# A change to a kernel

A Trainium2 kernel in raw Bass. Each change is traced through the code before it is run; then its result is given, and at the end why.

## The inputs

From the reference program:

~~~python
D_MODEL = 1024
BATCH = 1
SEQ = 256
DEPTH = 2
GRID_W = 64
ROPE_THETA = 10000.0
NORM_EPS = 1e-6
Q_BLOCK = 128
GDN_HEADS = 4
GDN_DK = 128
GDN_DV = 128
GDN_CONV = 5
GDN_CHUNK = 64
DIFF_HEADS = 4
DIFF_DQK = 64
DIFF_DV = 2 * DIFF_DQK
GQA_HEADS = 8
GQA_KV = 2
GQA_DH = 64
N_BRANCH = 3
GDN_W = GDN_HEADS * GDN_DV
DIFF_W = DIFF_HEADS * DIFF_DV
GQA_W = GQA_HEADS * GQA_DH
GDN_QKV = GDN_HEADS * (2 * GDN_DK + GDN_DV)
IN_SIZES = (
    GDN_QKV,
    GDN_W,
    2 * GDN_HEADS,
    2 * GDN_HEADS,
    DIFF_HEADS * 2 * DIFF_DQK,
    DIFF_HEADS * 2 * DIFF_DQK,
    DIFF_W,
    GQA_HEADS * GQA_DH,
    GQA_KV * GQA_DH,
    GQA_KV * GQA_DH,
    N_BRANCH * D_MODEL,
)
IN_COLS = sum(IN_SIZES)
N_GROUPS = 4
EXPERTS_PER_GROUP = 8
N_EXPERTS = N_GROUPS * EXPERTS_PER_GROUP
TOPK = 2
EXPERT_FF = 512
MOE_BLOCK = 256
kernel_name = 'hybrid_gdn_diff_axialgqa_hiermoe_encoder'
~~~

The reference program's inputs, by name, type and shape:

~~~text
x: float32 [1, 256, 1024]
attn_norm_w: float32 [2, 1024]
w_in: float32 [2, 1024, 7440]
gdn_conv_w: float32 [2, 5, 1536]
gdn_a_log: float32 [2, 2, 4]
gdn_dt_bias: float32 [2, 2, 4]
gdn_norm_w: float32 [2, 128]
diff_lambda: float32 [2, 4, 64]
diff_norm_w: float32 [2, 128]
gqa_q_norm_w: float32 [2, 64]
gqa_k_norm_w: float32 [2, 64]
w_branch_a: float32 [2, 512, 1024]
w_branch_b: float32 [2, 512, 1024]
w_branch_c: float32 [2, 512, 1024]
w_out: float32 [2, 1024, 1024]
ffn_norm_w: float32 [2, 1024]
router_group_w: float32 [2, 1024, 4]
router_group_b: float32 [2, 4]
router_expert_w: float32 [2, 1024, 32]
router_expert_b: float32 [2, 32]
expert_w_gate: float32 [2, 32, 1024, 512]
expert_w_up: float32 [2, 32, 1024, 512]
expert_w_down: float32 [2, 32, 512, 1024]
final_norm_w: float32 [1024]
~~~

## The kernel

This version passes the check below. Parts that the changes do not touch are left out, as marked.

~~~python
import concourse.bass as bass
from concourse import mybir
from contextlib import ExitStack
import math
F32 = mybir.dt.float32
F32R = mybir.dt.float32r
BF16 = mybir.dt.bfloat16
I32 = mybir.dt.int32
ALU = mybir.AluOpType
ACT = mybir.ActivationFunctionType
AX = mybir.AxisListType
P = 128
D_MODEL = 1024
SEQ = 256
NT = SEQ // P
KC = D_MODEL // P
EPS = 1e-6
# ... lines 18 to 20 left out
N_EXPERTS = 32
# ... lines 22 to 24 left out
CAP = 32
ROUTER = 8 + 32
ROUNDS = SEQ // CAP
SETS = 3
JOBS = 48
# ... lines 30 to 33 left out
UNITS = 5
# ... lines 35 to 37 left out
U_OUT = 18
N_FIXED = 20
K_IDENT, K_ONES, K_UF, K_UB, K_SF, K_SB = (128 * n for n in range(6))
K_FIRST = 768
K_LEVEL = K_FIRST + 2 * 32
K_SAME = K_LEVEL + 2 * (LEVELS - 1) * 64
K_UNIT = K_SAME + HEADS
# ... lines 45 to 51 stand in the diff
K_ALL = K_INDEX + 1
def shape_constants():
    import numpy as np
    c = np.zeros((P, K_ALL), np.float32)
    r, j = np.arange(P)[:, None], np.arange(P)[None, :]
# ... lines 57 to 62 left out
    part, row = np.arange(P) // 32, np.arange(P) % 32
# ... lines 64 to 79 left out
    def rope(pos, dim):
        inv = np.float32(1.0) / np.power(np.float32(10000.0), np.arange(0, dim, 2, dtype=np.float32) / np.float32(dim))
        ang = pos.astype(np.float32)[:, None] * inv[None, :].astype(np.float32)
        cos, sin = np.cos(ang), np.sin(ang)
        return np.concatenate([cos, cos], 1), np.concatenate([-sin, sin], 1)
    pos = np.arange(SEQ)
    cd, sd = rope(pos, 64)
    cr, sr = rope(pos // 64, 32)
# ... lines 88 to 94 stand in the diff
        c[:, K_LAM + 2 * l + 1] = 1.0 - init
    c[:, K_THR:K_THR + ROUNDS] = CAP * np.arange(ROUNDS)
    c[:, K_THR] = -1
    c[:, K_HALF:K_HALF + 16] = -0.5
    c[:, K_INDEX] = np.arange(P)
    return c
def encoder_trunk(nc, x, attn_norm_w, w_in, gdn_conv_w, gdn_a_log, gdn_dt_bias, gdn_norm_w, diff_lambda, diff_norm_w,
# ... lines 102 to 119 left out
    xn = sb("xn", NT * D_MODEL)
    cst = sb("cst", K_ALL)
    arena = sb("arena", 16160)
    par = sb("par", 1320)
    small = sb("small", 768)
    nbi = sb("nbi", N_EXPERTS, I32)
    ps = [top.enter_context(nc.psum_tensor(f"ps{i}", [P, 512], F32)) for i in range(8)]
    def view(t, at, *dims):
        n = math.prod(dims)
        v = t[:, at:at + n]
        if len(dims) == 1:
            return v
        names = "abcd"[:len(dims)]
        return v.rearrange(f"p ({' '.join(names)}) -> p {' '.join(names)}", **dict(zip(names, dims)))
# ... lines 134 to 143 left out
    X = view(x_sb, 0, NT, D_MODEL)
# ... lines 145 to 159 left out
    rw = param(KC, 64)
    rb = param(ROUTER)
    wba = param(KC, 16)
    convrows = param(128)
    assert p_at[0] <= 1320
    s_at = [0]
    def tiny(*dims):
# ... lines 167 to 173 stand in the diff
    bar = tiny(NT, 16)
    gc, gtot, egc, kdec = tiny(16), tiny(16), tiny(16), tiny(16)
    lprod, lsum, lexp = tiny(2, 64), tiny(2), tiny(2)
    nlam, ndl = tiny(1), tiny(1)
    hss, hrs = tiny(16), tiny(16)
    qss, qrs = tiny(NT, HEADS), tiny(NT, HEADS)
    mx, nmx, rsum, rinv = tiny(2, 4), tiny(2, 4), tiny(2, 4), tiny(2, 4)
    rl = tiny(2, 2)
    yss, yrs = tiny(16), tiny(16)
    logit = tiny(NT, ROUTER)
# ... lines 184 to 193 left out
    assigned_bf = exact[:, 2 * P:2 * P + NT * N_EXPERTS].rearrange("p (t e) -> p t e", t=NT)
    hot = view(arena, 2880, 5, NT, N_EXPERTS)
    weight, posn, hotw, hot0, hot1 = (hot[:, n] for n in range(5))
    hots = hot[:, 3:5]
    pair_sum = view(arena, 3700, ROUTER)
# ... lines 199 to 205 stand in the diff
    dqT, dkT = view(arena, 0, HEADS, SEQ), view(arena, 1024, HEADS, SEQ)
    dv = view(arena, 2048, NT, 512)
    cqT = view(arena, 3072, HEADS, SEQ)
    ckT = view(arena, 4096, 2, SEQ)
    cv = view(arena, 4608, NT, 128)
    squares, gqa_tmp = view(arena, 6912, 2, 512), view(arena, 7936, 512)
# ... lines 212 to 246 left out
    mergedT_hi, mergedT_lo = rounded("merged_high", "hT", 0, KC, SEQ), rounded("merged_low", "arena", 0, KC, SEQ)
    o_w_hi = rounded("o_w_high", "arena", 2048, 3, 512)
    b_HT_lo = rounded("b_hT_low", "arena", 11008, KC, SEQ)
    b_w_hi = rounded("b_w_high", "arena", 13056, 6, 512)
    w_lo = [rounded(f"w_low{n}", "ring", n * 4096, 4096) for n in range(UNITS)]
# ... lines 252 to 255 left out
    sel = view(arena, 0, NT, CAP)
    selw = view(arena, 64, NT, 4, CAP)
# ... lines 258 to 262 left out
    junk = view(arena, 0, NT, D_MODEL)
# ... lines 264 to 272 left out
    def bcast(ap, shape):
        return ap.broadcast_to(shape)
# ... lines 275 to 279 left out
    def sem_again(name, old):
        names[name] = sem(old)
        return names[name]
    landed = [sem(f"unit_landed{n}") for n in range(UNITS)]
    used_at = {}
    (m_sel, m_gathered, m_rows, m_turned, m_xg, m_tw, m_selwT, m_gu, m_sg, m_hid, m_hid_turned, m_hidT, m_down, m_y,
     m_end, m_scattered, m_chain, m_jobs, m_jobs_turned) = (
# ... lines 287 to 291 left out
    m_land = [sem(f"expert_landed{n}") for n in range(3 * SETS + 2)]
# ... lines 293 to 299 left out
    def unit_landed(eng, l, u):
        eng.wait_ge(landed[u % UNITS], 16 * (l * units_of(u % UNITS) + u // UNITS + 1))
    def load_unit(sp, l, u):
        if u >= UNITS:
            sp.wait_ge(*used_at[u - UNITS])
# ... lines 305 to 322 left out
        sp.dma_start(dst, src).then_inc(landed[u % UNITS], 16)
# ... lines 324 to 374 left out
    def load_tenth(sp, l, half):
# ... lines 376 to 378 left out
        part = slice(4 * half, 4 * half + 4)
        sp.dma_start(dst[:, :, part], src[:, :, part]).then_inc(m_land[3 * SETS], 16)
    def load_eleventh(sp, l):
        w = expert_w_up.rearrange("l e (p c) f -> (l e) p c f", c=KC)
        src = w[bass.ds(l * N_EXPERTS + SETS, 1)].rearrange("o p c f -> o p c f")
        sp.dma_start(eleventh[:, :].rearrange("p (o c f) -> p o c f", o=1, c=KC), src).then_inc(m_land[3 * SETS + 1], 16)
    def chain(eng, s):
        count = [0]
        def link(ins):
            count[0] += 1
            ins.then_inc(s, 1)
            eng.wait_ge(s, count[0])
# ... lines 391 to 406 left out
    z_sq, z_asked, z_root, z_w, z_out, z_y = (sem("z_" + n) for n in ("squares", "root_asked", "root", "gain", "stored", "y"))
    s_x, s_ident, s_cst = (top.enter_context(nc.semaphore(n)) for n in ("x_landed", "identity_landed", "constants_landed"))
    m_x = sem("m_x_written")
    a_squares, a_asked, a_root, a_spread, a_turned, a_convt, a_gain, a_ht = (
        sem("a_" + n) for n in ("squares", "root_asked", "root", "root_spread", "turned", "columns_turned", "gain", "hT"))
    a_banks, spread = ps[4:8], ps[3][:, 0:SEQ]
    b_hh, b_hl, b_hlp, b_hi, b_lo, b_used = (sem("b_" + n) for n in ("hT_high", "hT_low", "hT_low_pool", "w_high", "w_low", "w_used"))
# ... lines 414 to 433 left out
    def x_ready(eng, l):
        if l == 0:
            eng.wait_ge(s_x, 16)
        else:
            eng.wait_ge(m_x, 4)
    def project_sync(sp, l):
        if l == 0:
            sp.dma_start(cst[:, 0:P], consts[:, 0:P]).then_inc(s_ident, 16)
            sp.dma_start(cst[:, K_HALF:K_ALL], consts[:, K_HALF:K_ALL]).then_inc(s_ident, 16)
            sp.dma_start(X, x.rearrange("b (t p) d -> p (b t) d", p=P)).then_inc(s_x, 16)
            load_early(sp, l)
            load_unit(sp, l, 0)
            sp.dma_start(cst[:, P:K_HALF], consts[:, P:K_HALF]).then_inc(s_cst, 16)
# ... lines 447 to 454 left out
    def project_tensor(pe, l):
# ... lines 456 to 479 left out
        for q, (u, c, cols) in enumerate(chunks_b):
# ... lines 481 to 486 left out
            w, w_low = high_b(q), w_lo[u % UNITS][:, c * 512:c * 512 + cols]
            for t in range(NT):
                bank, tok = ps[(2 * n + t) % 4][:, 0:cols], slice(t * P, (t + 1) * P)
# ... lines 490 to 509 left out
    def project_scalar(act, l):
        def squares_of(i):
# ... lines 512 to 515 left out
            act.activation(squares[:, i % 2, 0:n], ps[i % 4][:, 0:n], ACT.Square).then_inc(b_sq, 1)
        def heads_out(i):
# ... lines 518 to 521 left out
            act.activation(dst[:, :, t * P:(t + 1) * P],
                           ps[4 + i % 2][:, 0:nh * P].rearrange("p (j q) -> p j q", j=nh), ACT.Copy).then_inc(b_out, 1)
        def high(j):
            act.wait_ge(a_ht, j + 1)
            act.activation(HT_hi[:, 2 * j:2 * j + 2], HT[:, 2 * j:2 * j + 2], ACT.Copy).then_inc(b_hh, 1)
        def w_high(q):
# ... lines 528 to 532 left out
            act.activation(high_b(q), unit8(u)[:, c, 0:cols], ACT.Copy).then_inc(b_hi, 1)
        x_ready(act, l)
        act.activation(junk[:, 0], X[:, 0], ACT.Square, accum_out=ss[:, 0:1]).then_inc(a_squares, 1)
# ... lines 536 to 568 left out
    def project_vector(v, l):
        link = chain(v, b_chain)
# ... lines 571 to 636 left out
        def w_low(q):
# ... lines 638 to 705 left out
    for l in range(depth):
# ... lines 707 to 727 left out
        chunks = [(u, j) for u in streamed for j in range(8)]
# ... lines 729 to 739 left out
        tok = (qtok, ktok, vtok)
        used_at.update({U_GQ + g: (d_fill, filled("proj", g)) for g in range(3)})
        with nc.Block() as block:
# ... lines 743 to 747 left out
            def _(pe):
# ... lines 749 to 780 left out
                def fill(kind, g, w):
                    f = fills_at[kind, g, w]
                    bank = ps[6 + f % 2]
# ... lines 784 to 842 left out
            def _(act):
# ... lines 844 to 851 left out
                def exps(s):
# ... lines 853 to 855 left out
                    for m in range(2):
                        for t in range(NT):
                            ins = act.activation(probs[:, s % 2, m, t], ps[2 * (s % 2) + m][:, t * SEQ:(t + 1) * SEQ], ACT.Exp,
                                                 bias=nmx[:, s % 2, 2 * m + t:2 * m + t + 1], scale=SCALE,
                                                 accum_out=rsum[:, s % 2, 2 * m + t:2 * m + t + 1])
                    ins.then_inc(c_exp, 1)
                def empty(kind, g, w):
                    f = fills_at[kind, g, w]
                    act.wait_ge(d_fill, f + 1)
                    bank = ps[6 + f % 2]
# ... lines 866 to 1021 left out
        e_lt, e_y, e_ym, e_z, e_xa, e_chain = (sem("e_" + n) for n in ("lt", "y", "ym", "z", "updated", "chain"))
# ... lines 1023 to 1049 left out
        with nc.Block() as block:
# ... lines 1051 to 1060 left out
            def _(pe):
# ... lines 1062 to 1078 left out
                def dense(q):
                    c = q % 8
                    if q < 8:
                        pe.wait_ge(f_hl, c // 2 + 1)
                    if q == 0:
                        pe.wait_ge(e_d, 4)
                    if q == 8:
                        pe.wait_ge(f_zc, 2)
                    pe.wait_ge(f_lo, q + 1)
                    u, j = chunks[q]
                    for t in range(NT):
                        tok = slice(t * P, (t + 1) * P)
                        pe.matmul(dense_at[t][:, :], HT_hi[:, c, tok], high_of(q), start=(c == 0), stop=False)
                        pe.matmul(dense_at[t][:, :], HT_hi[:, c, tok], chunk(u, j, low=True), start=False, stop=False)
                        ins = pe.matmul(dense_at[t][:, :], HT_lo[:, c, tok], high_of(q), start=False, stop=(c == KC - 1))
                    ins.then_inc(f_used, 1)
# ... lines 1095 to 1208 left out
            def _(act):
# ... lines 1210 to 1271 left out
                for G in (0, 2):
                    act.wait_ge(e_t6, G + 1)
                    act.activation(DT[:, G], heads3(tbank[G]), ACT.Copy).then_inc(e_dt_act, 1)
# ... lines 1275 to 1277 left out
                act.activation(DTm[0:64, 0:8, 64:P], y_at[0][0:64, :].rearrange("p (m n) -> p m n", m=8), ACT.Copy, scale=-1.0).then_inc(e_dt_act, 1)
                early_high(12)
                for d in range(2):
                    act.wait_ge(e_s, d + 1)
                    act.activation(S1[:, d], heads3(sbank[d]), ACT.Copy).then_inc(e_sc, 1)
# ... lines 1283 to 1285 left out
            def _(pool):
                def early_low(q):
                    u, j = chunks[q]
                    pool.wait_ge(f_hi, q + 1)
                    pool.tensor_tensor(chunk(u, j, low=True), chunk(u, j), high_of(q).bitcast(F32), ALU.subtract).then_inc(f_lo, 1)
# ... lines 1291 to 1318 left out
            def _(v):
# ... lines 1320 to 1352 left out
                for n in range(1, LEVELS + 1):
# ... lines 1354 to 1370 left out
                    if n < LEVELS:
                        for d in range(2):
# ... lines 1373 to 1375 left out
                            v.tensor_tensor(x, x, z_at[d][:, 0:P].rearrange("p (m b s) -> p m b s", m=8, s=1 << n), ALU.subtract).then_inc(e_xa, 1)
# ... lines 1377 to 1402 left out
                for d in range(2):
# ... lines 1404 to 1407 left out
                    v.tensor_tensor(R2[:, d], vtok[:, t], R2[:, d], ALU.subtract).then_inc(e_r, 1)
# ... lines 1409 to 1418 left out
        with nc.Block() as block:
# ... lines 1420 to 1428 left out
            def _(pe):
# ... lines 1430 to 1435 left out
                def product(u):
                    for j in range(8):
                        q = ended[u] - 7 + j
                        if u in U_BRANCH:
# ... lines 1440 to 1442 left out
                            if j == 4 and u != U_BRANCH[0]:
                                pe.wait_ge(f_m, 4 * U_BRANCH.index(u))
# ... lines 1445 to 1455 left out
                        for t in range(NT):
                            tok = slice(t * P, (t + 1) * P)
                            w, w_low = high_of(q), chunk(u, j, low=True)
# ... lines 1459 to 1484 left out
            def _(act):
# ... lines 1486 to 1501 left out
                def squares():
                    act.activation(ysq_a, oa.rearrange("p t h e -> p (t h e)"), ACT.Square).then_inc(f_sq, 1)
# ... lines 1504 to 1510 left out
                for q, (u, j) in enumerate(chunks):
# ... lines 1512 to 1517 left out
                    if q > first:
                        act.activation(high_of(q), chunk(u, j), ACT.Copy).then_inc(f_hi, 1)
# ... lines 1520 to 1522 left out
                for c in range(3):
                    act.activation(o_w_hi[:, c], unit8(U_OUT)[:, c], ACT.Copy).then_inc(f_hi, 1)
                act.wait_ge(f_t, 4)
                for q in range(2):
                    act.activation(mergedT_hi[:, 2 * q:2 * q + 2].rearrange("p c t -> p (c t)"), ps[q][:, :], ACT.Copy).then_inc(f_yh, 1)
            @block.vector
            def _(v):
                link = chain(v, f_chain)
                ask, got = root_asker(v, f_asked, f_root)
                def low(y):
                    n = ORDER.index(y)
                    v.wait_ge(f_yh, n + 1)
                    for j in range(2):
                        part = slice(2 * j, 2 * j + 2)
# ... lines 1537 to 1544 left out
                def norm_b():
                    got()
                    v.tensor_tensor(yb.rearrange("p t (h e) -> p (t h) e", h=HEADS), yb.rearrange("p t (h e) -> p (t h) e", h=HEADS),
                                    bcast(yrs[:, 0:8].unsqueeze(2), [P, 8, DH]), ALU.mult).then_inc(f_yn, 1)
# ... lines 1549 to 1552 left out
                def norm_a():
                    got()
                    v.tensor_tensor(oa.rearrange("p t h e -> p (t h) e"), oa.rearrange("p t h e -> p (t h) e"),
                                    bcast(yrs[:, 8:16].unsqueeze(2), [P, 8, DH]), ALU.mult).then_inc(f_on, 1)
# ... lines 1557 to 1561 left out
                def merge(k, n):
                    v.wait_ge(f_used, ended[U_BRANCH[k]] + 1 - (4 if n == 0 else 0))
                    for t in range(NT):
# ... lines 1565 to 1569 left out
                        else:
                            link(v.tensor_tensor(sig[:, i % 4], ps[2 * n + t][:, :], sig[:, i % 4], ALU.mult))
                            v.tensor_tensor(dst, dst, sig[:, i % 4], ALU.add).then_inc(f_m, 1)
# ... lines 1573 to 1579 left out
                for q, (u, j) in enumerate(chunks):
                    if q < first:
                        continue
                    if q > first:
                        v.wait_ge(f_hi, q + 1)
                        v.tensor_tensor(chunk(u, j, low=True), chunk(u, j), high_of(q).bitcast(F32), ALU.subtract).then_inc(f_lo, 1)
                    for f, *args in follows.get(q, []):
                        f(*args)
                for c in range(3):
                    v.wait_ge(f_hi, len(chunks) + c + 1)
                    v.tensor_tensor(w_lo[U_OUT % UNITS][:, c * 512:(c + 1) * 512], unit8(U_OUT)[:, c], o_w_hi[:, c].bitcast(F32),
                                    ALU.subtract).then_inc(f_lo, 1)
                v.wait_ge(f_yh, 4)
                v.tensor_tensor(mergedT_lo[:, 0:2].rearrange("p c t -> p (c t)"), ps[0][:, :],
                                mergedT_hi[:, 0:2].rearrange("p c t -> p (c t)").bitcast(F32), ALU.subtract).then_inc(f_yl, 1)
# ... lines 1595 to 1599 left out
        h_t, h_mh, h_ml, h_hi, h_lo, h_used, h_x, h_sq, h_xt, h_xt_act, h_xt_dve, h_xn, h_chain = (
            sem_again("h_" + n, "e_" + old) for n, old in (
                ("turned", "gc"), ("merged_high", "gc_copied"), ("merged_low", "gc_rows"), ("w_high", "kk"), ("w_low", "diff"), ("w_used", "exp"),
                ("residual", "masked"), ("squares", "lt"), ("x_turned", "y"), ("xT_act", "ym"), ("xT_dve", "z"), ("xn", "updated"), ("chain", "chain")))
        h_asked, h_root, h_gain = (sem_again("h_" + n, "e_" + old) for n, old in (("root_asked", "u"), ("root", "v"), ("router_gain", "kd")))
        used_at.update({U_OUT + n: (h_used, KC * (n + 1)) for n in range(2)})
        chunks = [(U_OUT + n, c) for n in range(2) for c in range(KC)]
        h_r, h_rt, h_rs, h_gm, h_ge, h_e1, h_ev, h_a, h_pos, h_nb = (
            sem_again("h_" + n, "e_" + old) for n, old in (
                ("router", "s"), ("router_copied", "s_copied"), ("router_turned", "ks"), ("group_max", "r"), ("group_exp", "o"), ("pair", "small"),
                ("pair_exp", "qk_masked"), ("assigned", "inverse_turned"), ("pos", "dt"), ("jobs_counted", "jobs")))
        def x_half(n):
            return X[:, :, n * 512:(n + 1) * 512]
# ... lines 1613 to 1626 stand in the diff
            for i in range(apart):
                for k in range(SETS):
                    of_expert(i, k)
            with eng.Fori(apart, N_EXPERTS // SETS) as i:
                for k in range(SETS):
                    of_expert(i, k)
            for k in range(N_EXPERTS % SETS):
                of_expert(N_EXPERTS // SETS, k)
            eng.free_register(J)
        with nc.Block() as block:
            @block.sync
            def _(sp):
# ... lines 1639 to 1646 left out
                sp.wait_ge(h_used, 2 * KC)
# ... lines 1648 to 1651 left out
                sp.wait_ge(h_nb, 1)
# ... lines 1653 to 1675 left out
                if l + 1 == depth:
                    sp.dma_start(fw, final_norm_w.rearrange("(o d) -> o d", o=1).broadcast_to([P, D_MODEL])).then_inc(z_w, 16)
# ... lines 1678 to 1695 left out
                    sp.wait_ge(z_out, 16 * NT)
            @block.tensor
            def _(pe):
                def turn_x(n):
# ... lines 1700 to 1715 stand in the diff
                    for c in range(4, KC):
                        for t in range(NT):
                            ins = pe.transpose(ps[c // 2][:, (c % 2) * SEQ + t * P:(c % 2) * SEQ + (t + 1) * P],
# ... lines 1719 to 1724 stand in the diff
                    if c >= 2:
# ... lines 1726 to 1749 stand in the diff
                    residual(q)
                pe.wait_ge(h_a, 1)
                pe.matmul(ps[5][:, 0:32], strict_bf, assigned_bf[:, 0], start=True, stop=True)
                pe.matmul(ps[5][:, 32:64], strict_bf, assigned_bf[:, 1], start=True, stop=False)
# ... lines 1754 to 1768 left out
                def scatter():
                    for t in range(NT):
                        for q in range(4):
                            part = slice(32 * q, 32 * q + 32)
# ... lines 1773 to 1775 left out
                def job(J, i, k, r):
# ... lines 1777 to 1780 left out
                    for u in range(2):
                        from_spare = k == 0 and isinstance(i, int) and i == 1
                        if from_spare:
                            pe.wait_ge(m_land[3 * SETS + u], (32, 16)[u])
                        elif k == 0:
                            pe.wait_ge(m_land[u], max(i * 16, 16) if isinstance(i, int) else pe.snap(i * 16))
# ... lines 1787 to 1799 left out
                    for c in range(4):
                        for g in range(4):
                            part = slice(32 * g, 32 * g + 32)
# ... lines 1803 to 1815 left out
                                            start=(c == 0), stop=(c == 3))
                    ins.then_inc(m_down, 1)
                pe.wait_ge(h_xn, NT)
                gather(1)
# ... lines 1820 to 1839 stand in the diff
                    if q == 5:
                        for n in (2, 3):
                            act.wait_ge(h_t, n - 1)
                            act.activation(mergedT_hi[:, 2 * n:2 * n + 2].rearrange("p c t -> p (c t)"), ps[n][:, :], ACT.Copy).then_inc(h_mh, 1)
                    if c == 0:
                        unit_landed(act, l, u)
# ... lines 1846 to 1857 stand in the diff
                    act.activation(XN[:, t].rearrange("p (c f) -> p c f", c=KC), X[:, t].rearrange("p (f c) -> p c f", c=KC), ACT.Copy,
                                   scale=rstd[:, t:t + 1]).then_inc(h_xn, 1)
                act.wait_ge(h_gm, 1)
                for t in range(NT):
                    ins = act.activation(gexp[:, t], logit[:, t, 0:4], ACT.Exp, bias=ngm[:, t:t + 1], accum_out=gsum[:, t:t + 1])
# ... lines 1863 to 1865 left out
                def job(J, i, k, r):
# ... lines 1867 to 1869 left out
                    act.activation(hidT.rearrange("p c s -> p (c s)"), bank_c[:, 0:P], ACT.Copy).then_inc(m_hidT, 1)
                    act.wait_ge(m_down, J)
                    act.activation(ymoe, bank_d[:, 0:256], ACT.Copy).then_inc(m_y, 1)
                act.wait_ge(h_nb, 1)
                jobs(act, job)
                act.wait_ge(m_scattered, 1)
                for q in (0, 2):
                    act.activation(X[:, :, q * 256:(q + 1) * 256], ps[q][:, :].rearrange("p (t n) -> p t n", t=NT), ACT.Copy).then_inc(m_x, 1)
                if l + 1 < depth:
                    project_scalar(act, l + 1)
                else:
                    act.wait_ge(m_x, 4)
                    act.activation(fin[:, 0], X[:, 0], ACT.Square, accum_out=ss[:, 0:1]).then_inc(z_sq, 1)
# ... lines 1883 to 1894 stand in the diff
                    v.tensor_tensor(mergedT_lo[:, 2 * n:2 * n + 2].rearrange("p c t -> p (c t)"), ps[n][:, :],
                                    mergedT_hi[:, 2 * n:2 * n + 2].rearrange("p c t -> p (c t)").bitcast(F32), ALU.subtract).then_inc(h_ml, 1)
                merged_low(1)
                for t in range(NT):
                    dst = merged[:, t, 512:D_MODEL]
                    link(v.tensor_tensor(sig[:, 2 + t], ps[2 + t][:, :], sig[:, 2 + t], ALU.mult))
                    v.tensor_tensor(dst, dst, sig[:, 2 + t], ALU.add).then_inc(f_m, 1)
                for q, (u, c) in enumerate(chunks):
# ... lines 1903 to 1907 left out
                            merged_low(n)
                    v.wait_ge(h_hi, q - 2)
                    v.tensor_tensor(w_lo[u % UNITS][:, c * 512:(c + 1) * 512], unit8(u)[:, c], o_w_hi[:, q % 3].bitcast(F32),
                                    ALU.subtract).then_inc(h_lo, 1)
# ... lines 1912 to 1929 stand in the diff
                link(ins)
                v.tensor_scalar(ngm, gmax8[:, :, 0], -1.0, None, ALU.mult).then_inc(h_gm, 1)
                for t in range(NT):
                    ins = v.max_index(idx3[:, t], gmax8[:, t], logit[:, t, 0:8])
                link(ins)
                link(v.tensor_tensor(gother, bcast(cst[:, K_IOTA:K_IOTA + N_GROUPS].unsqueeze(1), [P, NT, N_GROUPS]),
                                     bcast(idx3[:, :, 0:1], [P, NT, N_GROUPS]), ALU.not_equal))
                link(v.scalar_tensor_tensor(emask.rearrange("p t (g e) -> p t g e", g=N_GROUPS), bcast(gother.unsqueeze(3), [P, NT, N_GROUPS, PER_GROUP]),
                                            -1e30, logit[:, :, 8:ROUTER].rearrange("p t (g e) -> p t g e", g=N_GROUPS), ALU.mult, ALU.add))
# ... lines 1939 to 1941 left out
                v.tensor_tensor(e1, etop[:, :, 1], etop[:, :, 0], ALU.subtract).then_inc(h_e1, 1)
# ... lines 1943 to 1945 left out
                for k in range(2):
                    ins = v.tensor_tensor(hots[:, k], bcast(cst[:, K_IOTA:K_IOTA + N_EXPERTS].unsqueeze(1), [P, NT, N_EXPERTS]),
                                          bcast(idx3[:, :, k:k + 1], [P, NT, N_EXPERTS]), ALU.is_equal)
                link(ins)
# ... lines 1950 to 1956 stand in the diff
                    v.tensor_copy(rows, bank_a[:, 0:256]).then_inc(m_rows, 1)
                def gained(J):
                    v.wait_ge(m_turned, J)
                    v.tensor_tensor(xg.rearrange("p (g h) s -> p h g s", h=2), bank_a[:, 256:512].rearrange("p (h g s) -> p h g s", h=2, g=4),
                                    bcast(g_ffn.rearrange("p (g h) -> p h g", h=2).unsqueeze(3), [P, 2, 4, CAP]),
# ... lines 1962 to 1968 stand in the diff
                link(v.tensor_reduce(nbf[:, :], over, AX.X, ALU.add))
                v.tensor_copy(nbi[:, :], nbf[:, :]).then_inc(h_nb, 1)
# ... lines 1971 to 1985 stand in the diff
                link(v.reciprocal(gprob, gsum))
                link(v.reciprocal(esum, esum))
                link(v.tensor_tensor(w01[:, :, 0], gprob, esum, ALU.mult))
                link(v.tensor_tensor(w01[:, :, 1], w01[:, :, 0], e1, ALU.mult))
                for t in range(NT):
                    ins = v.tensor_scalar(hotw[:, t], hot0[:, t], w01[:, t, 0:1], None, ALU.mult)
                link(ins)
                for t in range(NT):
# ... lines 1994 to 2004 stand in the diff
                    select(e_next, r_next)
                    rows_out(v.snap(J + 1))
                    v.wait_ge(m_sg, J)
                    v.tensor_tensor(hid.rearrange("p (c f) -> p f c", c=4), bank_b[:, P:2 * P].rearrange("p (f c) -> p f c", c=4),
# ... lines 2009 to 2011 left out
                    v.tensor_copy(selwT.rearrange("p t q -> p (t q)"), bank_c[:, 256:512]).then_inc(m_selwT, 1)
# ... lines 2013 to 2016 left out
                for q in (1, 3):
                    v.tensor_copy(X[:, :, q * 256:(q + 1) * 256], ps[q][:, :].rearrange("p (t n) -> p t n", t=NT)).then_inc(m_x, 1)
                if l + 1 < depth:
                    project_vector(v, l + 1)
                else:
                    v.wait_ge(m_x, 4)
                    v.tensor_tensor_reduce(fin[:, 1], X[:, 1], X[:, 1], 1.0, 0.0, ALU.mult, ALU.add, accum_out=ss[:, 1:2]).then_inc(z_sq, 1)
                    v.wait_ge(z_sq, NT)
                    v.tensor_scalar(rstd, ss, 1.0 / D_MODEL, EPS, ALU.mult, ALU.add).then_inc(z_asked, 1)
                    v.wait_ge(z_root, 1)
                    v.wait_ge(z_w, 16)
                    for t in range(NT):
                        v.scalar_tensor_tensor(fin[:, t], X[:, t], rstd[:, t:t + 1], fw, ALU.mult, ALU.mult).then_inc(z_y, 1)
            @block.gpsimd
            def _(pool):
                pool.tensor_tensor(rw, rw, bcast(g_router.unsqueeze(2), [P, KC, 64]), ALU.mult).then_inc(h_gain, 1)
                pool.tensor_tensor(pair_sum, ident[:, 0:ROUTER], ident[:, 64:64 + ROUTER], ALU.add).then_inc(h_gain, 1)
# ... lines 2034 to 2067 left out
~~~

## The check

Each version is built for the chip and then run in the instruction-level simulator with its race detector on. The run must end, and the outputs must be finite and agree with the reference within bounds. A version can fail by a data race, a semaphore race, a deadlock, NaN or inf, wrong values, a read of memory that it has not written, or a refusal by the build. The simulator fills memory that was never written with NaN and refuses most reads of bytes that still belong to an earlier tile.

## Change 1, to the kernel above

~~~diff
--- before.py
+++ after.py
@@ -45,7 +45,7 @@
 K_COSD = K_UNIT + 32
 K_SIND, K_COSG, K_SING = K_COSD + 128, K_COSD + 256, K_COSD + 384
 K_IOTA = K_COSD + 512
-K_LAM = K_IOTA + SEQ
+K_LAM = K_IOTA + SEQ + 1
 K_THR = K_LAM + 4
 K_HALF = K_THR + 8
 K_INDEX = K_HALF + 16
@@ -88,7 +88,7 @@
     cc, sc = rope(pos % 64, 32)
     for at, t in ((K_COSD, cd), (K_SIND, sd), (K_COSG, np.concatenate([cr, cc], 1)), (K_SING, np.concatenate([sr, sc], 1))):
         c[:, at:at + 128] = t.reshape(NT, P, 64).transpose(1, 0, 2).reshape(P, 128)
-    c[:, K_IOTA:K_IOTA + SEQ] = np.arange(SEQ)
+    c[:, K_IOTA:K_IOTA + SEQ + 1] = np.arange(SEQ + 1)
     for l in range(2):
         init = 0.8 - 0.6 * math.exp(-0.3 * l)
         c[:, K_LAM + 2 * l] = init
@@ -167,7 +167,7 @@
         v = view(small, s_at[0], *dims)
         s_at[0] += math.prod(dims)
         return v
-    ss, rstd = tiny(NT), tiny(NT)
+    ss, rstd, ss_late = tiny(NT), tiny(NT), tiny(NT)
     beta, gg = tiny(2, NT, HEADS), tiny(2, NT, HEADS)
     sp_a, sp_b = tiny(2, NT, HEADS), tiny(2, NT, HEADS)
     aexp = tiny(8)
@@ -199,7 +199,7 @@
     XT, routed = view(xn, 0, KC, SEQ), view(arena, 2048, SEQ)
     nbf = view(arena, 3296, N_EXPERTS)
     over = view(arena, 3328, N_EXPERTS, 8)
-    jend, jstart = view(arena, 3584, N_EXPERTS), view(arena, 3616, N_EXPERTS)
+    jend = view(arena, 3584, N_EXPERTS)
     jf = view(arena, 3648, 2)
     jcmp = view(arena, 3652, 2, N_EXPERTS)
     jobtab = top.enter_context(nc.sbuf_tensor("jobtab", [P, 2 * JOBS], I32))[:, :].rearrange("p (a j) -> p a j", a=2)
@@ -1613,14 +1613,18 @@
         bank_a, bank_b, bank_c, bank_d = ps[4:8]
         wd = [expert_slot(3 * k + 2).rearrange("p (c n) -> p c n", c=4) for k in range(SETS)]
         h_kept = sem_again("h_residual_kept", "e_x_spread")
+        h_first = sem_again("h_first_tokens", "e_x_spread_vector")
+        h_rt_dve = sem_again("h_router_copied_vector", "e_blocks_vector")
         def gate_up(k):
             pair = ring[:, 3 * k * 4096:(3 * k + 2) * 4096] if k < 2 else view(arena, 3872, 8192)
             return pair.rearrange("p (u c g f) -> p u c g f", u=2, c=KC, g=4)
-        def jobs(eng, body, apart=0):
+        def count_of(eng, e):
+            return eng.value_load(nbi[0:1, bass.ds(e, 1)], min_val=1, max_val=ROUNDS)
+        def jobs(eng, body, apart=0, first_count=None):
             J = eng.alloc_register(f"jobs{l}")
             eng.reg_mov(J, 1)
             def of_expert(i, k):
-                n = eng.value_load(nbi[0:1, bass.ds(i * SETS + k, 1)], min_val=1, max_val=ROUNDS)
+                n = first_count if first_count is not None and isinstance(i, int) and (i, k) == (0, 0) else count_of(eng, i * SETS + k)
                 with eng.Fori(0, n) as r:
                     body(eng.snap(J), i, k, r)
                     eng.reg_add(J, J, 1)
@@ -1700,16 +1704,16 @@
                     for t in range(NT):
                         pe.wait_ge(h_x, 2 * n + t + 1)
                         for c in range(4):
-                            ins = pe.transpose(ps[2 * n + c // 2][:, (c % 2) * SEQ + t * P:(c % 2) * SEQ + (t + 1) * P],
+                            ins = pe.transpose(ps[2 * t + c // 2][:, (c % 2) * P:(c % 2 + 1) * P],
                                                X[:, t, n * 512 + c * P:n * 512 + (c + 1) * P], ident)
-                            if t == NT - 1 and c % 2:
+                            if c % 2:
                                 ins.then_inc(h_xt, 1)
-                def router(n):
-                    pe.wait_ge(h_xt_act, n + 1)
-                    pe.wait_ge(h_xt_dve, n + 1)
+                def router(n, t):
+                    pe.wait_ge(h_xt_act, NT * n + t + 1)
+                    pe.wait_ge(h_xt_dve, NT * n + t + 1)
                     for c in range(4 * n, 4 * n + 4):
                         part = slice(64 * (c % 2), 64 * (c % 2) + 64)
-                        ins = pe.matmul(ps[4][part, 0:SEQ], rw[:, c], XT[:, c], start=(c < 2), stop=(c >= KC - 2))
+                        ins = pe.matmul(ps[4 + t][part, 0:P], rw[:, c], XT[:, c, t * P:(t + 1) * P], start=(c < 2), stop=(c >= KC - 2))
                     return ins
                 def turn_merged():
                     pe.wait_ge(f_m, 12)
@@ -1719,6 +1723,13 @@
                                                merged[:, t, c * P:(c + 1) * P], ident)
                         if c % 2:
                             ins.then_inc(h_t, 1)
+                def dense(q, t):
+                    u, c = chunks[q]
+                    w, w_low = o_w_hi[:, q % 3], w_lo[u % UNITS][:, c * 512:(c + 1) * 512]
+                    bank, tok = ps[4 + 2 * (u - U_OUT) + t][:, :], slice(t * P, (t + 1) * P)
+                    pe.matmul(bank, mergedT_hi[:, c, tok], w, start=(c == 0), stop=False)
+                    pe.matmul(bank, mergedT_hi[:, c, tok], w_low, start=False, stop=False)
+                    return pe.matmul(bank, mergedT_lo[:, c, tok], w, start=False, stop=(c == KC - 1))
                 for q, (u, c) in enumerate(chunks):
                     if q == 3:
                         turn_merged()
@@ -1726,24 +1737,26 @@
                         pe.wait_ge(h_ml, c // 2)
                     if q >= 3:
                         pe.wait_ge(h_lo, q - 2)
-                    w, w_low = o_w_hi[:, q % 3], w_lo[u % UNITS][:, c * 512:(c + 1) * 512]
-                    for t in range(NT):
-                        bank, tok = ps[4 + 2 * (u - U_OUT) + t][:, :], slice(t * P, (t + 1) * P)
-                        pe.matmul(bank, mergedT_hi[:, c, tok], w, start=(c == 0), stop=False)
-                        pe.matmul(bank, mergedT_hi[:, c, tok], w_low, start=False, stop=False)
-                        ins = pe.matmul(bank, mergedT_lo[:, c, tok], w, start=False, stop=(c == KC - 1))
-                    ins.then_inc(h_used, 1)
+                    if q < len(chunks) - 2:
+                        for t in range(NT):
+                            ins = dense(q, t)
+                        ins.then_inc(h_used, 1)
                     if q == KC + 2:
                         turn_x(0)
                     if q == KC + 4:
                         pe.wait_ge(h_gain, 2)
-                        router(0)
+                        for t in range(NT):
+                            router(0, t)
+                dense(len(chunks) - 2, 0)
+                dense(len(chunks) - 1, 0).then_inc(h_first, 1)
+                dense(len(chunks) - 2, 1).then_inc(h_used, 1)
+                dense(len(chunks) - 1, 1).then_inc(h_used, 1)
                 turn_x(1)
-                router(1).then_inc(h_r, 1)
-                pe.wait_ge(h_rt, 1)
-                for t in range(NT):
-                    ins = pe.matmul(ps[5][:, 128 + t * ROUTER:128 + (t + 1) * ROUTER], routed[:, t * P:(t + 1) * P], pair_sum, start=True, stop=True)
-                ins.then_inc(h_rs, 1)
+                for t in range(NT):
+                    router(1, t).then_inc(h_r, 1)
+                for t in range(NT):
+                    pe.wait_ge((h_rt, h_rt_dve)[t], 1)
+                    pe.matmul(ps[6 + t][:, 0:ROUTER], routed[:, t * P:(t + 1) * P], pair_sum, start=True, stop=True).then_inc(h_rs, 1)
                 def residual(q):
                     return pe.matmul(ps[q][:, :].rearrange("p (t n) -> p t n", t=NT), ident, X[:, :, q * 256:(q + 1) * 256], start=True, stop=True)
                 for q in range(3):
@@ -1820,20 +1833,26 @@
                 residual(3).then_inc(h_kept, 1)
                 turn(1)
                 pe.matmul(ps[6][:, 0:SEQ], ident, XN[:, 0, 0:SEQ], start=True, stop=True)
+                pe.wait_ge(h_nb, 1)
+                first_count = count_of(pe, 0)
                 pe.wait_ge(m_jobs, 1)
                 for n in range(2):
                     ins = pe.transpose(bank_c[0:1, 256 + n * P:256 + (n + 1) * P], jf[:, n:n + 1], ident)
                 ins.then_inc(m_jobs_turned, 1)
-                jobs(pe, job, apart=2)
+                jobs(pe, job, apart=2, first_count=first_count)
                 pe.wait_ge(m_end, 1)
                 scatter().then_inc(m_scattered, 1)
                 if l + 1 < depth:
                     project_tensor(pe, l + 1)
             @block.scalar
             def _(act):
-                def xT_out(n):
-                    act.wait_ge(h_xt, 2 * n + 2)
-                    act.activation(XT[:, 4 * n + 2:4 * n + 4].rearrange("p c t -> p (c t)"), ps[2 * n + 1][:, :], ACT.Copy).then_inc(h_xt_act, 1)
+                def xT_out(n, t):
+                    act.wait_ge(h_xt, 4 * n + 2 * t + 2)
+                    act.activation(XT[:, 4 * n + 2:4 * n + 4, t * P:(t + 1) * P], ps[2 * t + 1][:, 0:SEQ].rearrange("p (c t) -> p c t", c=2),
+                                   ACT.Copy).then_inc(h_xt_act, 1)
+                def squares(n, t, out, total):
+                    act.wait_ge(h_x, 2 * n + t + 1)
+                    act.activation(out, X[:, t, n * 512:(n + 1) * 512], ACT.Square, accum_out=total[:, t:t + 1]).then_inc(h_sq, 1)
                 for q, (u, c) in enumerate(chunks):
                     if q < 3:
                         continue
@@ -1846,12 +1865,17 @@
                     act.wait_ge(h_used, q - 2)
                     act.activation(o_w_hi[:, q % 3], unit8(u)[:, c], ACT.Copy).then_inc(h_hi, 1)
                     if q == KC + 5:
-                        xT_out(0)
-                act.wait_ge(h_x, 3)
-                act.activation(junk[:, 0], X[:, 0], ACT.Square, accum_out=ss[:, 0:1]).then_inc(h_sq, 1)
-                xT_out(1)
+                        for t in range(NT):
+                            xT_out(0, t)
+                    if q == KC + 6:
+                        for t in range(NT):
+                            squares(0, t, view(xn, 1536 - 512 * t, 512), ss)
+                squares(1, 0, view(xn, 0, 512), ss_late)
+                xT_out(1, 0)
+                squares(1, 1, view(xn, 512, 512), ss_late)
+                xT_out(1, 1)
                 act.wait_ge(h_r, 1)
-                act.activation(routed, ps[4][:, 0:SEQ], ACT.Copy).then_inc(h_rt, 1)
+                act.activation(routed[:, 0:P], ps[4][:, 0:P], ACT.Copy).then_inc(h_rt, 1)
                 act.wait_ge(h_root, 1)
                 act.wait_ge(h_x, 4)
                 for t in range(NT):
@@ -1883,12 +1907,16 @@
             @block.vector
             def _(v):
                 link = chain(v, h_chain)
-                def xT_out(n):
-                    v.wait_ge(h_xt, 2 * n + 1)
-                    v.tensor_copy(XT[:, 4 * n:4 * n + 2].rearrange("p c t -> p (c t)"), ps[2 * n][:, :]).then_inc(h_xt_dve, 1)
+                def xT_out(n, t):
+                    v.wait_ge(h_xt, 4 * n + 2 * t + 1)
+                    v.tensor_copy(XT[:, 4 * n:4 * n + 2, t * P:(t + 1) * P],
+                                  ps[2 * t][:, 0:SEQ].rearrange("p (c t) -> p c t", c=2)).then_inc(h_xt_dve, 1)
                 def residual(n):
-                    v.wait_ge(h_used, KC * (n + 1))
                     for t in range(NT):
+                        if n and t == 0:
+                            v.wait_ge(h_first, 1)
+                        else:
+                            v.wait_ge(h_used, KC * (n + 1))
                         dst = X[:, t, n * 512:(n + 1) * 512]
                         v.tensor_tensor(dst, dst, ps[4 + 2 * n + t][:, :], ALU.add).then_inc(h_x, 1)
                 def merged_low(n):
@@ -1912,18 +1940,21 @@
                     if q == KC + 1:
                         residual(0)
                     if q == KC + 5:
-                        xT_out(0)
+                        for t in range(NT):
+                            xT_out(0, t)
+                v.wait_ge(h_sq, 2)
+                link(v.tensor_scalar(ss, ss, 1.0 / D_MODEL, EPS, ALU.mult, ALU.add))
                 residual(1)
-                xT_out(1)
-                v.wait_ge(h_x, 4)
-                v.tensor_tensor_reduce(junk[:, 1], X[:, 1], X[:, 1], 1.0, 0.0, ALU.mult, ALU.add, accum_out=ss[:, 1:2]).then_inc(h_sq, 1)
-                v.wait_ge(h_sq, NT)
-                v.tensor_scalar(rstd, ss, 1.0 / D_MODEL, EPS, ALU.mult, ALU.add).then_inc(h_asked, 1)
+                for t in range(NT):
+                    xT_out(1, t)
+                v.wait_ge(h_sq, 4)
+                v.scalar_tensor_tensor(rstd, ss_late, 1.0 / D_MODEL, ss, ALU.mult, ALU.add).then_inc(h_asked, 1)
+                v.wait_ge(h_r, 2)
+                v.tensor_copy(routed[:, P:SEQ], ps[5][:, 0:P]).then_inc(h_rt_dve, 1)
                 v.wait_ge(h_root, 1)
-                v.wait_ge(h_rs, 1)
-                for t in range(NT):
-                    ins = v.scalar_tensor_tensor(logit[:, t], ps[5][:, 128 + t * ROUTER:128 + (t + 1) * ROUTER], rstd[:, t:t + 1], rb,
-                                                 ALU.mult, ALU.add)
+                for t in range(NT):
+                    v.wait_ge(h_rs, t + 1)
+                    ins = v.scalar_tensor_tensor(logit[:, t], ps[6 + t][:, 0:ROUTER], rstd[:, t:t + 1], rb, ALU.mult, ALU.add)
                 link(ins)
                 for t in range(NT):
                     ins = v.max(gmax8[:, t], logit[:, t, 0:8])
@@ -1950,7 +1981,7 @@
                 v.tensor_tensor(assigned_bf, hot0, hot1, ALU.add).then_inc(h_a, 1)
                 def select(e, r):
                     for t in range(NT):
-                        ins = v.tensor_scalar(sel[:, t], cst[:, bass.ds(r * CAP + K_IOTA, CAP)], posn[:, t, bass.ds(e, 1)], None, ALU.is_equal)
+                        ins = v.tensor_scalar(sel[:, t], cst[:, bass.ds(r * CAP + K_IOTA + 1, CAP)], posn[:, t, bass.ds(e, 1)], None, ALU.is_equal)
                     ins.then_inc(m_sel, 1)
                 def rows_out(J):
                     v.wait_ge(m_gathered, J)
@@ -1962,7 +1993,6 @@
                                     ALU.mult).then_inc(m_xg, 1)
                 v.wait_ge(h_pos, 1)
                 link(v.scalar_tensor_tensor(posn, ps[5][:, 0:64].rearrange("p (t e) -> p t e", t=NT), 1.0, assigned_bf, ALU.add, ALU.mult))
-                link(v.tensor_scalar(posn, posn, -1.0, None, ALU.add))
                 select(0, 0)
                 link(v.tensor_tensor(over, bcast(ps[5][:, 64:96].unsqueeze(2), [P, N_EXPERTS, 8]),
                                      bcast(cst[:, K_THR:K_THR + 8].unsqueeze(1), [P, N_EXPERTS, 8]), ALU.is_gt))
@@ -1971,15 +2001,13 @@
                 index = cst[:, K_INDEX:K_INDEX + 1]
                 link(v.tensor_tensor_scan(jend, cst[:, K_ONES:K_ONES + N_EXPERTS], nbf, 0.0, ALU.mult, ALU.add))
                 v.tensor_scalar(jcmp[:, 0], jend, index, None, ALU.is_le)
-                link(v.tensor_tensor(jstart, jend, nbf, ALU.subtract))
-                link(v.scalar_tensor_tensor(jcmp[:, 1], jstart, index, jstart, ALU.is_le, ALU.mult))
+                link(v.scalar_tensor_tensor(jcmp[:, 1], jend, index, jend, ALU.is_le, ALU.mult))
                 rows_out(1)
-                link(v.tensor_reduce(jf[:, 0:1], jcmp[:, 0], AX.X, ALU.add))
-                v.tensor_scalar(jf[:, 0:1], jf[:, 0:1], float(N_EXPERTS - 1), None, ALU.min)
+                v.tensor_reduce(jf[:, 0:1], jcmp[:, 0], AX.X, ALU.add)
                 link(v.tensor_reduce(jf[:, 1:2], jcmp[:, 1], AX.X, ALU.max))
+                v.tensor_scalar(jf[:, 0:1], jf[:, 0:1], -1.0, 1.0 - N_EXPERTS, ALU.mult, ALU.max)
+                v.tensor_scalar(jf[:, 1:2], jf[:, 1:2], index, 1.0 - ROUNDS, ALU.subtract, ALU.max).then_inc(m_jobs, 1)
                 gained(1)
-                link(v.tensor_tensor(jf[:, 1:2], index, jf[:, 1:2], ALU.subtract))
-                v.tensor_scalar(jf[:, 1:2], jf[:, 1:2], float(ROUNDS - 1), None, ALU.min).then_inc(m_jobs, 1)
                 v.wait_ge(h_ge, 1)
                 v.wait_ge(h_ev, 1)
                 v.tensor_scalar(esum, e1, 1.0, None, ALU.add)
@@ -1994,11 +2022,11 @@
                     ins = v.scalar_tensor_tensor(weight[:, t], hot1[:, t], w01[:, t, 1:2], hotw[:, t], ALU.mult, ALU.add)
                 link(ins)
                 v.wait_ge(m_jobs_turned, 1)
-                link(v.tensor_copy(jobtab[0:1], bank_c[0:1, 256:512].rearrange("p (a j) -> p a j", a=2)[:, :, 0:JOBS]))
+                link(v.tensor_scalar(jobtab[0:1], bank_c[0:1, 256:512].rearrange("p (a j) -> p a j", a=2)[:, :, 0:JOBS], -1.0, None, ALU.mult))
                 def job(J, i, k, r):
                     e = i * SETS + k
                     for t in range(NT):
-                        v.tensor_scalar(selw[:, t], bcast(cst[:, bass.ds(r * CAP + K_IOTA, CAP)].unsqueeze(1), [P, 4, CAP]),
+                        v.tensor_scalar(selw[:, t], bcast(cst[:, bass.ds(r * CAP + K_IOTA + 1, CAP)].unsqueeze(1), [P, 4, CAP]),
                                         posn[:, t, bass.ds(e, 1)], weight[:, t, bass.ds(e, 1)], ALU.is_equal, ALU.mult)
                     e_next = v.value_load(jobtab[0:1, 0, bass.ds(J, 1)], min_val=0, max_val=N_EXPERTS - 1)
                     r_next = v.value_load(jobtab[0:1, 1, bass.ds(J, 1)], min_val=0, max_val=ROUNDS - 1)
~~~

### Trace

1. The hunks in order.
- K_IOTA grows by one column, and K_LAM, K_THR, K_HALF and K_INDEX shift by one. The iota fill gets SEQ + 1 values.
- `small` gains `ss_late` (2 words). `jstart` goes.
- Two semaphores are added by `sem_again`: `h_first` and `h_rt_dve`. `jobs` gets `first_count`.
- PE: `turn_x` goes to banks `2t + c//2`, and `router(n, t)` to `ps[4+t]`. The last two dense chunks are reordered by token tile, and the router sums land in `ps[6+t]`.
- PE reads the first count after `h_nb`.
- ACT: `xT_out` is per tile, the squares are in quarters with scratch in `xn`, and only `routed[:, 0:P]` is copied.
- DVE: `xT_out` and `residual` are per tile, the sums of squares are split, and `routed[:, P:SEQ]` is copied here. `posn` stays one-based, and the job table is negated.

2. Does the iota shift overrun? For r = 7 the slice starts at K_IOTA + 225 and is 32 wide, so it ends at offset 256, the last filled column. `posn` is (count + 1) * assigned: 0 when unassigned, else from 1. With r = 0 the slice holds 1..32. The match set equals the old one, since unassigned rows meet no 0. `K_ALL` is derived, and the constant DMAs are cut by names.

3. Is the job table the same? `jend` of the previous expert is `jstart` of the current one, so the maximum of (jend <= index) * jend is the current start, and 0 for the first expert. `jf0` becomes max(-x, -31). `jf1` becomes max(start - index, -7). The copy multiplies by -1.0, giving min(x, 31) and min(index - start, 7), both at least 0. Beyond the last job the value differs but stays between 0 and 7. The first reduce is followed by a linked reduce, and one intervening DVE op plus the link's wait precede the in-place scalings. The engine is FIFO, so `m_jobs` follows both writes. The PSUM source of `jobtab` is one tensor input, which is legal.

4. Do the transposes count right? Each (n, t) gives two increments, at c = 1 and c = 3. DVE waits 4n + 2t + 1 and ACT waits 4n + 2t + 2, so for n = 1, t = 1 they wait 7 and 8, of 8 in total. Banks 0 to 3 are reused by `turn_x(1)`. PE has already passed `h_xt_act` and `h_xt_dve` at 1 and 2 in `router(0, t)`, so the first copies are finished. `turn_x(0)` now also writes banks 2 and 3, which held turned merged data. PE waited `h_ml` up to 3 by c = 6, and that comes from the DVE reads, with ACT's high copy feeding the subtraction.

5. Does the dense tail stall? At q = 15 ACT waits `h_used` 13, reached after dense(12), which is still in the loop. DVE then gives `h_lo` 13, and PE passes q = 15. The tail uses `o_w_hi` slots 2 and 0, both live. `h_used` is 14 after the loop and 16 after the tail. At q = 12 PE waits in `router(0, 0)` for ACT at q = 13, which needs `h_used` 11. PE has given 13 by then, so there is no cycle.

6. Do the DVE residuals and PE share a bank? `h_first` follows dense(15, 0), the end of bank 6. DVE then reads bank 6 while PE writes bank 7. Tile 1 waits `h_used` 16. `turn_x(1)` waits `h_x` 3 and 4, so both banks are read before the router sums reuse them.

7. Banks 4 and 5 for the router: `turn_x(0)` waits `h_x` 1 and 2, so both earlier sums have been taken. Starts at c = 0 and c = 1 touch separate partition halves of each bank, which are separate zero regions. Each logit reads `ps[6+t]` after `h_rs` t + 1, and PE waits `h_a` before its later work on bank 5. Those reads precede `h_a` in DVE order.

8. The squares scratch. `squares(0, 0)` writes xn 1536..2047 and `squares(0, 1)` writes 1024..1535, that is XT columns c = 6, 7 and c = 4, 5, not yet written. DVE waits `h_sq` 2 before `xT_out(1, ·)`. ACT's own later XT write sits behind `h_xt`, which descends from that DVE wait. `squares(1, 0)` writes c = 0, 1 and `squares(1, 1)` writes c = 2, 3, read by `router(0, ·)`. `h_x` 3 comes after `h_first`, issued after those matmuls, and the Trainium skill's tensor engine page says that matmuls complete in program order. Ordered.

9. Sum of squares: `ss` becomes first/D + EPS under a link, and `rstd` is `ss_late`/D + `ss` after `h_sq` 4. The value is right.

10. What does ACT's `act.wait_ge(h_r, 1)` now cover? Before, `router(1).then_inc(h_r, 1)` marked the end of every router matmul. Now `router(1, 0)` gives 1 and `router(1, 1)` gives 2. ACT waits only 1, copies `routed[:, 0:P]`, waits `h_root` 1 and `h_x` 4, and then writes `XN[:, 0]` and `XN[:, 1]`.

11. Which bytes are they? XT is `view(xn, 0, KC, SEQ)`. The line that defines XN is left out. The buffer `xn` has NT * D_MODEL words, exactly XN's shape, so XN over `xn` is the likely reading, though not printed. Then `XN[:, 0]` is words 0..1023, XT c = 0..3, no longer read. `XN[:, 1]` is words 1024..2047, XT c = 4..7, which `router(1, 1)` reads as `XT[:, c, P:2P]`.

12. Does anything else order that read before the write? `h_root` answers `h_asked`, which DVE raises after `h_sq` 4 and before its own `v.wait_ge(h_r, 2)`. `h_x` 4 precedes `turn_x(1)` for tile 1. `h_rt` flows from ACT to PE, not back. The body that answers `h_asked` is left out, and nothing printed makes it wait for `h_r` 2. ACT can thus reach `XN[:, 1]` with `router(1, 1)` unfinished as far as semaphores show. In time, the root and the whole `XN[:, 0]` activation lie between, so values would probably survive.

13. Remaining places. `count_of(pe, 0)` follows `h_nb`, and DVE gives `h_nb` before `rows_out(1)`, on which `turn(1)` depends, so there is no stall. `first_count` serves only the integer (0, 0). `routed` overlaps `o_w_hi` slot 0, last read by dense(15, 1), and both copies follow `h_r`. The clearing of the two reused semaphores and the size left in `small` stand in omitted lines.

14. Weighing: the arithmetic, counts and banks close. What stands is the weakened `h_r` wait: a write of `XN[:, 1]` by ACT against PE's read of XT c = 4..7, if XN lies in `xn`. A detector that goes by ordering would report it in layer 0, before any wrong value. The forecast is a data race, with a pass remaining possible if XN lies elsewhere or an unseen wait orders the root.

Verdict before the run: it fails with a data race (chance of passing: 40 in 100).

### Result

The version failed with a data race.

~~~text
RaceCondition: Single-core race (core 0)
WRITE(xn) without proper synchronization with prior op READ(xn) which is PE instruction #1585, but this WRITE is only synchronized with PE instructions through #1584.
Prior Instruction I-4222 :  PE Matmult wait:S[e_z]>=4 out=[dt.float32@ps5_set:[[512, 64], [1, 128]]] in=[dt.float32@xn_set+1152:[[2048, 128], [1, 128]], dt.float32@par_set+750:[[1320, 128], [1, 64]]] start_tensor_calc=False stop_tensor_calc=False tile_size=(128, 64) tile_position=(0, 0) 
Current Instruction I-6364 : ACT Activation out=[dt.float32@xn_set+1024:[[2048, 128], [1, 1024]]] in=[dt.float32@x_sb_set+1024:[[2048, 128], [1, 8], [8, 128]], 0, dt.float32@small_set+3:[[768, 128], [1, 1]], 0] func=ActivationFunctionType.Copy  update:S[e_updated]++1
~~~

## Trying a fix

Steps 10 to 12 found it: PE #1585 is the c = 4 matmul of `router(1, 1)`, reading `xn` from 1152 = 1024 + 128 after `h_xt_dve` 4. ACT's `XN[:, 1]` write starts at 1024, covered only through #1584, `router(1, 0)`'s end; ACT needs `h_r` 2.

~~~diff
--- before.py
+++ after.py
@@ -1879,4 +1879,5 @@
                 act.wait_ge(h_root, 1)
                 act.wait_ge(h_x, 4)
+                act.wait_ge(h_r, 2)
                 for t in range(NT):
                     act.activation(XN[:, t].rearrange("p (c f) -> p c f", c=KC), X[:, t].rearrange("p (f c) -> p c f", c=KC), ACT.Copy,
~~~

The second `h_r` increment marks the last matmul of `router(1, 1)`, so both `XN` writes then follow every read of `XT`. PE reaches it from copies that ACT issued earlier, and waits `h_rt` only afterwards, so no cycle arises. The count is 2 and no space is added. A second fault in the later job code or the reused semaphores could still show, but the printed orders close, so a pass is likely. Chance of passing: 83 in 100.

The patched version passed the check.

The run confirms that `act.wait_ge(h_r, 2)` closes the race and that no further fault stops the check; the patched version was not run on a chip. The patch cures the fault. It keeps the split by token tile, but holds `XN[:, 0]` for `router(1, 1)` as well, although that write touches only XT c = 0..3. Waiting inside the loop, before tile 1, would hold only the write that needs it; that form was not run.

## Why change 1 failed

The rule, from the message, is that a write must be ordered after every earlier read of its bytes. Before the change, `router(1).then_inc(h_r, 1)` came after both tiles' reads, so the same `act.wait_ge(h_r, 1)` protected both `XN` writes. The Trainium skill's page "Trainium Architecture — The Big Picture" calls unsynced concurrent access to the same memory a real hazard. A chip is therefore exposed too; the failing version was not run on one.

The trace in hindsight. The cause was found, and steps 10 to 12 decided it. Step 11 rested on the left-out definition of XN. The message settles that it lies in `xn`, with tile 1 at 1024, and also that the unseen root body gave no order. The patched version's pass supports the closings of the other steps in the simulator only.

To carry over. When one increment after a whole group of instructions is split into one per part, check every wait on that semaphore for all that it protected: a later overwrite of the group's input as well as the read of its output.
